# A change to a kernel

A Trainium2 kernel in Tile. Each change is traced through the code before it is run; then its result is given, and at the end why.

## The inputs

From the reference program:

~~~python
D_MODEL = 1024
BATCH = 1
SEQ = 256
DEPTH = 1
PLE_DIM = 256
EPS = 1e-6
SSD_HEADS = 16
SSD_HEAD_DIM = 64
SSD_INNER = SSD_HEADS * SSD_HEAD_DIM
SSD_GROUPS = 2
SSD_STATE = 64
SSD_CONV = 4
SSD_CHUNK = 128
SSD_CONV_CH = SSD_INNER + 2 * SSD_GROUPS * SSD_STATE
ATT_HEADS = 16
ATT_HEAD_DIM = 64
ATT_INNER = ATT_HEADS * ATT_HEAD_DIM
MOBA_BLOCK = 256
MOBA_TOPK = 3
MOBA_QCHUNK = 16
ROPE_THETA = 10000.0
IN_SPLITS = (SSD_INNER, SSD_CONV_CH, SSD_HEADS, ATT_INNER, ATT_INNER, ATT_INNER, D_MODEL, D_MODEL)
IN_WIDTH = 7440
N_GROUPS = 4
EXPERTS_PER_GROUP = 8
TOPK_IN_GROUP = 2
D_EXPERT = 256
kernel_name = "hybrid_ssd_moba_hiermoe_block"
~~~

The reference program's inputs, by name, type and shape:

~~~text
x: float32 [1, 256, 1024]
p: float32 [1, 1, 256, 256]
positions: int32 [1, 256]
attn_norm_w: float32 [1, 1024]
w_in: float32 [1, 1024, 7440]
conv_w: float32 [1, 4, 1280]
conv_b: float32 [1, 1280]
dt_bias: float32 [1, 16]
a_log: float32 [1, 16]
d_skip: float32 [1, 16]
ssd_norm_w: float32 [1, 1024]
w_ssd_out: float32 [1, 1024, 1024]
w_attn_out: float32 [1, 1024, 1024]
w_out: float32 [1, 1024, 1024]
moe_norm_w: float32 [1, 1024]
w_router_group: float32 [1, 1024, 4]
b_router_group: float32 [1, 4]
w_router_expert: float32 [1, 1024, 32]
b_router_expert: float32 [1, 32]
w_exp_gate: float32 [1, 4, 8, 1024, 256]
w_exp_up: float32 [1, 4, 8, 1024, 256]
w_exp_down: float32 [1, 4, 8, 256, 1024]
ple_norm_w: float32 [1, 1024]
w_ple: float32 [1, 256, 1024]
w_ple_gate: float32 [1, 1024, 1024]
final_norm_w: float32 [1024]
~~~

## The kernel

This version passes the check below. Parts that the changes do not touch are left out, as marked.

~~~python
from collections import deque
import numpy as np
import concourse.bass as bass
import concourse.tile as tile
from concourse import mybir
from concourse.bass import ds
F32 = mybir.dt.float32
F32R = mybir.dt.float32r
BF16 = mybir.dt.bfloat16
I32 = mybir.dt.int32
U32 = mybir.dt.uint32
AF = mybir.ActivationFunctionType
OP = mybir.AluOpType
AX = mybir.AxisListType
ET = mybir.EngineType
PSUM = bass.MemoryType.PSUM
DRAM = bass.MemoryType.DRAM
P = 128
D = 1024
S = 256
NT = S // P
NK = D // P
NE = 32
CAP = 32
PREFETCH = {100: 4, 108: 1, 130: 4, 140: 2, 150: 2, 158: 1, 168: 1, 170: 1, 171: 5}
SPLIT_AHEAD = 2
SPLIT_UNTIL = 32
LOAD_AHEAD = 4
LOAD_UNTIL = 26
NPRE = 25
FIRST = 1
SCORES_FIRST = 200
NT1 = ((6, 0), (7, 0))
OUT_ACT = 384
GU_ORDER = {(7, 1): ((0, 1, 2), (3,))}
EARLY_SPLITS = 5
SPLIT_FIRST = 260
PLE_AT = 72
EMBED_AT = 6
MAXOV = 16
EPS = 1e-6
NPAGE = 26
NQUART = 4
BIG = -1.0e30
MAGIC = 12582912.0
IN_CHUNKS = (
# ... lines 47 to 52 left out
def columns(widths):
    at, o = {}, 0
    for n, w in widths:
        at[n] = (o, w)
        o += w
    return at, o
CST, CSTW = columns((("slot1", 32), ("io32", 32), ("gid", 32), ("io16", 16), ("eid", 1), ("r32", 8)))
PAR, PARW = columns((("mnw", 8), ("pnw", 8), ("br", 36), ("even", 8)))
EARLY, EARLYW = columns((("triu", 128), ("zero", 128), ("cmask", 128), ("ones", 128), ("invf", 32),
                         ("cw", 40), ("cb", 10), ("snw", 8), ("dskip", 8), ("alog", 16), ("dtb", 16)))
CSAW = EARLY["cw"][0]
# ... lines 64 to 67 left out
    parts = []
    e = -2
    for _ in range(6):
# ... lines 71 to 76 left out
def split_row_blocks(w, cols):
    out = []
    for c0, cw in cols:
        for h in range(2):
            out.append(w[h * 512:(h + 1) * 512, c0:c0 + cw].reshape(4, P, cw).transpose(1, 0, 2).reshape(-1))
    return np.concatenate(out)
def rows_apart(w):
    e, r, c = w.shape
    return np.ascontiguousarray(w.reshape(e, r // P, P, c).transpose(0, 2, 1, 3)).reshape(e, r, c)
def feature_cols(v):
    return v.reshape(-1, P).T
def halves_apart(w):
    e, r, c = w.shape
    return np.ascontiguousarray(w.reshape(e, 2, P, 2, c // 2).transpose(0, 2, 3, 1, 4)).reshape(e, 2 * r, c // 2)
# ... lines 91 to 95 left out
    def put(n, v):
        m, d = (CST, c) if n in CST else (EARLY, ca)
        d[:, m[n][0]:m[n][0] + m[n][1]] = v
# ... lines 99 to 148 left out
def build(tc, nc, A, out):
    from contextlib import ExitStack
    with ExitStack() as ctx:
        ctx.enter_context(tc.manual_schedule(engines={ET.SP}))
        emit(ctx, tc, nc, A, out)
def emit(ctx, tc, nc, A, out):
    V, SC, PE, G, SP = nc.vector, nc.scalar, nc.tensor, nc.gpsimd, nc.sync
    kp = ctx.enter_context(tc.tile_pool(name="keep", bufs=1))
    sm = ctx.enter_context(tc.tile_pool(name="small", bufs=2))
    pgp = ctx.enter_context(tc.tile_pool(name="pages", bufs=NPAGE))
    qp = ctx.enter_context(tc.tile_pool(name="quarter", bufs=NQUART))
    psp = ctx.enter_context(tc.tile_pool(name="psum", bufs=1, space=PSUM))
    drp = ctx.enter_context(tc.tile_pool(name="dram", bufs=1, space=DRAM))
    def pg(shape, name, dt=F32):
        return pgp.tile([P] + shape, dt, tag="pg", name=name)
    def qt(shape, name, dt=F32):
        return qp.tile([P] + shape, dt, tag="qt", name=name)
    def acc(name, n=2):
        return [psp.tile([P, 512], F32, tag="acc", name=f"{name}_{i}", bufs=4) for i in range(n)]
    def ps1(shape, name, parts=P, dt=F32):
        return psp.tile([parts] + shape, dt, tag="s", name=name, bufs=2)
    def ps2(shape, name, parts=P, dt=F32):
        return psp.tile([parts] + shape, dt, tag="pt", name=name, bufs=1)
    def ps3(shape, name, parts=P):
        return psp.tile([parts] + shape, F32, tag="o", name=name, bufs=1)
    mm = lambda o, l, r, start, stop: PE.matmul(o, l, r, start=start, stop=stop, skip_group_check=True)
    def mmh(o, l, r, start, stop):
        with tc.high_priority(offset=FIRST):
            mm(o, l, r, start, stop)
    def late(f):
        return lambda *a, **k: tc.keep_in_program_order(f(*a, **k))
    cst = kp.tile([P, CSTW], F32, name="cst")
    par = kp.tile([P, PARW], F32, name="par")
    C = lambda n: cst[:, CST[n][0]:CST[n][0] + CST[n][1]]
    R = lambda n: par[:, PAR[n][0]:PAR[n][0] + PAR[n][1]]
    x_sb = pg([NT, D], "x_sb")
    early = pg([2048], "early")
    E_ = lambda n: early[:, EARLY[n][0]:EARLY[n][0] + EARLY[n][1]]
    eo = [EARLYW]
    def et(shape, parts=P):
        n = int(np.prod(shape))
        a = early[0:parts, eo[0]:eo[0] + n]
        eo[0] += n
        assert eo[0] <= 2048
        if len(shape) == 1:
            return a
        names = "abcd"[:len(shape)]
        return a.rearrange(f"p ({' '.join(names)}) -> p {' '.join(names)}", **dict(zip(names, shape)))
    xn = pg([NT, D], "xn")
    ident = kp.tile([P, P], F32, name="ident")
# ... lines 199 to 203 left out
    def spread(row, ones, name):
        for c, o in enumerate(acc(name)):
            mm(o, ones, row[0:1, 512 * c:512 * c + 512], True, True)
            SC.copy(row[:, 512 * c:512 * c + 512], o)
# ... lines 208 to 221 left out
    def w_load(b):
        n, h, src, off, cw = blocks[b]
        t = pg([4, cw], f"wr{b}")
        raws[b] = t
        tf = t.rearrange("p k c -> p (k c)")
        for o, n in ((0, 2 * cw), (2 * cw, 2 * cw)) if b == 0 else ((0, 4 * cw),):
            SP.dma_start(tf[:, o:o + n], bass.AP(tensor=A[src].tensor, offset=A[src].offset + off + o,
                                                 ap=[[4 * cw, P], [1, n]]))
    def split(hi, lo, raw, pieces, scales=None):
        n = raw.shape[1]
        if scales is not None:
            for i in range(n):
                sc = scales[:, i:i + 1]
                SC.activation(hi[:, i], raw[:, i], AF.Copy, scale=sc)
                V.scalar_tensor_tensor(lo[:, i], raw[:, i], sc, hi[:, i].bitcast(F32), op0=OP.mult, op1=OP.subtract)
            return
        st = n // pieces
        for i in range(pieces):
            split_rows(hi, lo, raw, slice(i * st, (i + 1) * st))
    def split_rows(hi, lo, raw, s):
        SC.copy(hi[:, s], raw[:, s])
        V.tensor_tensor(lo[:, s], raw[:, s], hi[:, s].bitcast(F32), op=OP.subtract)
    def w_split(b):
        cw = blocks[b][4]
        his[b], los[b] = pg([4, cw], f"wh{b}", F32R), pg([4, cw], f"wl{b}", F32R)
        with tc.high_priority(offset=SPLIT_FIRST if b > 2 else 1):
            split(his[b], los[b], raws.pop(b), 2)
# ... lines 249 to 251 left out
    pos_i = kp.tile([P, NT], I32, name="pos_i")
    rank_c = kp.tile([P, 2 * P], BF16, name="rank_c")
# ... lines 254 to 256 left out
    mhalf = kp.tile([P, 4], F32, name="mhalf")
    G.memset(xn[0:1, 1, 0:P], 1.0)
    G.memset(mhalf, -0.5)
    def rms_inv(ss, n, scale, eps, name, E=V):
        v = sm.tile([P, n], F32, name="v" + name, tag="rv")
        r = sm.tile([P, n], F32, name="r" + name, tag="rr")
        E.tensor_scalar(v, ss, scale, eps, op0=OP.mult, op1=OP.add)
        G.tensor_tensor(r, v, mhalf[:, 0:n], op=OP.pow)
        return r
    hT_hi, hT_lo = pg([NK, S], "hT_hi", F32R), pg([NK, S], "hT_lo", F32R)
    inv1 = {}
    def norm_factor(t):
        if t == 0:
            ss = sm.tile([P, 2], F32, name="ss0")
# ... lines 271 to 273 left out
            tot = sm.tile([P, 1], F32, name="tot0")
            V.tensor_tensor(tot, ss[:, 0:1], ss[:, 1:2], op=OP.add)
        else:
# ... lines 277 to 279 left out
            tot = sm.tile([P, 1], F32, name="tot1")
            SC.activation(pg([D], "sq1"), x_sb[:, t, :], AF.Square, accum_out=tot)
        inv1[t] = rms_inv(tot, 1, 1.0 / D, EPS, f"a{t}")
    def norm_scale(t):
        for j in range(2):
            s = slice(512 * j, 512 * j + 512)
            if t:
                SC.activation(xn[:, t, s], xn[:, t, s], AF.Copy, scale=inv1[t])
            else:
                V.scalar_tensor_tensor(xn[:, t, s], x_sb[:, t, s], inv1[t], anb[:, s], op0=OP.mult, op1=OP.mult)
    def norm_transpose(t, j, between=lambda: None):
        ts_ = slice(t * P, (t + 1) * P)
        pt = ps1([4, P], f"hTp{t}{j}")
        for k4 in range(4):
            k = 4 * j + k4
            PE.transpose(pt[:, k4, :], xn[:, t, k * P:(k + 1) * P], ident)
        between()
        ks = slice(4 * j, 4 * j + 4)
        SC.copy(hT_hi[:, ks, ts_], pt)
        V.tensor_tensor(hT_lo[:, ks, ts_], pt, hT_hi[:, ks, ts_].bitcast(F32), op=OP.subtract)
    start = tc.manual_schedule(engines={ET.PE, ET.Activation, ET.DVE})
    start.__enter__()
    def row_splits(b):
        his[b], los[b] = (pg([4, blocks[b][4]], f"w{i}{b}", F32R) for i in "hl")
        rows = iter(range(4))
        def some_rows():
            i = next(rows)
            split_rows(his[b], los[b], raws[b], slice(i, i + 1))
            if i == 3:
                raws.pop(b)
        return some_rows
# ... lines 311 to 320 left out
    CW = lambda tap, f: cwh[:, tap * 10 + f:tap * 10 + f + 1]
    CB = lambda f: cwh[:, 40 + f:41 + f]
    trig = {}
    def emit_trig():
        W = NT * 32
        work = pg([2048], "trig")
# ... lines 327 to 331 left out
        posf = sm.tile([P, NT], F32, name="posf", tag="posf")
# ... lines 333 to 340 left out
        V.tensor_scalar(rd, pr, MAGIC, MAGIC, op0=OP.add, op1=OP.subtract)
        V.tensor_tensor(pr, pr, rd, op=OP.subtract)
# ... lines 343 to 345 left out
        V.tensor_scalar(r2, q, MAGIC, MAGIC, op0=OP.add, op1=OP.subtract)
        V.tensor_tensor(q, q, r2, op=OP.subtract)
# ... lines 348 to 355 left out
    T = {}
# ... lines 357 to 398 left out
    def ensure(b, ahead=None):
        if ahead is None:
            ahead = SPLIT_AHEAD if b < SPLIT_UNTIL else 1
        while splitted[0] <= min(b + ahead, len(blocks) - 1):
            while loaded[0] <= min(splitted[0] + (LOAD_AHEAD if b < LOAD_UNTIL else 1), len(blocks) - 1):
                w_load(loaded[0])
                loaded[0] += 1
            w_split(splitted[0])
            splitted[0] += 1
    def conv_silu(ps, raw, u, f0, nf, name):
        for i in range(nf // 2):
            SC.copy(raw[:, 2 * i:2 * i + 2], ps[i])
        for f in range(nf):
            SC.activation(u[:, f, :], ps[f // 2][:, f % 2, :], AF.Identity, scale=CW(3, f0 + f), bias=CB(f0 + f))
        for f in range(nf):
            for d in (1, 2, 3):
                V.scalar_tensor_tensor(u[:, f, d:S], raw[:, f, 0:S - d], CW(3 - d, f0 + f), u[:, f, d:S],
                                       op0=OP.mult, op1=OP.add)
        SC.activation(raw, u, AF.Tanh)
        V.scalar_tensor_tensor(u, raw, 1.0, u, op0=OP.add, op1=OP.mult)
    def ev_bc():
        ssd_s = pg([4, 512], "ssd_s")
        T["ssd_s"] = ssd_s
        raw = ssd_s[:, 0].rearrange("p (f s) -> p f s", f=2)
        T["bc"] = ssd_s[:, 1].rearrange("p (f s) -> p f s", f=2)
        conv_silu(T.pop("ps_bc"), raw, T["bc"], 8, 2, "bc")
    def ev_x(c):
        if c == 0:
            T["xraw"] = pg([NK, S], "xraw")
            T["xs"] = pg([NK, S], "xsT")
        s = slice(4 * c, 4 * c + 4)
        conv_silu(T.pop(f"ps_x{c}"), T["xraw"][:, s], T["xs"][:, s], 4 * c, 4, f"x{c}")
        if c == 1:
            T.pop("xraw")
# ... lines 433 to 450 left out
    def ev_z(c):
        ps = T.pop(f"ps_z{c}")
        if c == 0:
            T["gz"] = pg([NK, S], "gz")
        for i in range(2):
            g = T["gz"][:, 4 * c + 2 * i:4 * c + 2 * i + 2]
            SC.activation(g, ps[i], AF.Tanh, scale=0.5)
            V.scalar_tensor_tensor(g, g, 1.0, ps[i], op0=OP.add, op1=OP.mult)
    def ev_g(n, c):
        ps = T.pop(f"ps_{n}{c}")
        if c == 0:
            T["t" + n] = pg([NK, S], "t" + n)
        for i in range(2):
            SC.activation(T["t" + n][:, 4 * c + 2 * i:4 * c + 2 * i + 2], ps[i], AF.Tanh, scale=0.5)
# ... lines 465 to 470 left out
        SC.activation(u, ab, AF.Exp, scale=-1.0)
        V.tensor_scalar(d, u, 2.0, None, op0=OP.add)
        V.reciprocal(d, d)
        V.tensor_tensor(s, u, d, op=OP.mult)
        V.tensor_tensor(z, s, s, op=OP.mult)
# ... lines 476 to 478 left out
        V.scalar_tensor_tensor(q, q, 2.0, s, op0=OP.add, op1=OP.mult)
# ... lines 480 to 486 left out
    def ssd():
# ... lines 488 to 505 left out
        scr = drp.tile([16, NT, P], F32, name="scr")
        SP.dma_start(scr, acT)
        LT = []
# ... lines 509 to 538 left out
        XC = pg([NT, D], "XC")
# ... lines 540 to 561 left out
        for _ in range(4):
# ... lines 563 to 583 left out
    def ssd_norm():
# ... lines 585 to 595 left out
        sc_ = sm.tile([P, 4], F32, name="ssqc", bufs=1)
        V.tensor_copy(sc_.rearrange("p (g t) -> p g t", g=2), pss[:, :, :, 0])
        inv = rms_inv(sc_, 4, 1.0 / 512, 4 * EPS, "ssd")
        for _ in range(3):
# ... lines 600 to 638 left out
    def attention():
# ... lines 640 to 642 left out
        def scores(f):
# ... lines 644 to 653 left out
            m, nm, su = (sm.tile([P, 4], F32, name=f"{n}{f}", tag=n, bufs=3) for n in ("m", "nm", "su"))
# ... lines 655 to 671 left out
        def trans(h):
            pt = ps2([3, P], f"eT{h}")
            for j in range(3):
                PE.transpose(pt[:, j, :], ex[h][:, j * P:(j + 1) * P], ident)
            (SC.copy if h % 2 else V.tensor_copy)(ex[h].rearrange("p (a b) -> p a b", a=3), pt)
# ... lines 677 to 702 left out
    EW = {}
    PG_ORDER = [(0, 0), (0, 1), (1, 0), (1, 1)]
    pgraw, tail = [], {}
    nload = [0]
    def expert_load(e, w):
        if w[0] == "d":
            if w != "d1":
                EW["d", e] = pg([4, 512], f"wd{e}")
            r = slice(2 * int(w[1]), 2 * int(w[1]) + 2) if w[1:] else slice(0, 4)
            SP.dma_start(EW["d", e][:, r], A["w_d"][e].rearrange("(p r) d -> p r d", r=4)[:, r])
        else:
            t = pg([NK, 256], f"w{w}{e}")
            SP.dma_start(t, A["w_" + w][e].rearrange("(p k) f -> p k f", k=NK))
            EW[w, e] = t
    def ple_load():
        tail["wple"] = pg([2, D], "wple")
        SP.dma_start(tail["wple"], A["w_ple"].rearrange("(k p) d -> p k d", p=P))
    def rows_load():
        page = pg([D + 2 * NT * 256], "rows")
        tail["pin"] = page[:, 0:NT * 256].rearrange("p (t f) -> p t f", t=NT)
        SP.dma_start(tail["pin"], A["p"].rearrange("(t p) f -> p t f", p=P))
        tail["fnw"] = page[:, NT * 256:NT * 256 + D]
        SP.dma_start(tail["fnw"][0:1], A["fnw"])
        tail["pT"] = page[:, NT * 256 + D:].rearrange("p (k s) -> p k s", k=2)
        G.memset(tail["pT"][0:1, 0, 0:P], 1.0)
    def ple_gate_load(kh, c):
        raw = pg([4, 512], f"pgr{kh}{c}")
        SP.dma_start(raw.rearrange("p k c -> p (k c)"),
                     bass.AP(tensor=A["w_pg"].tensor, offset=A["w_pg"].offset + (2 * c + kh) * P * 2048,
                             ap=[[2048, P], [1, 2048]]))
        pgraw.append(raw)
    queue = deque((expert_load, 4 * q + j, w) for q in range(NE // 4) for w in "gud" for j in range(4))
    for _ in range(4):
        queue.pop()
    queue.extend((expert_load, NE - 4 + j, w) for w in ("d0", "d1") for j in range(4))
    queue.insert(PLE_AT, (ple_load,))
    queue.insert(PLE_AT, (rows_load,))
    queue.extend((ple_gate_load, kh, c) for kh, c in PG_ORDER[:2])
    def prefetch(n):
        for _ in range(min(n, len(queue))):
            f, *a = queue.popleft()
            f(*a)
            nload[0] += 1
    sides = deque()
    def step(n=1):
        for _ in range(n):
            while sides:
                try:
                    next(sides[0])
                    break
                except StopIteration:
                    sides.popleft()
    step_no = [0]
    PRE = PREFETCH
    def tick():
        step()
        step_no[0] += 1
        prefetch(PRE.get(step_no[0], 0))
    def run(gen):
        for _ in gen:
            tick()
    b = 0
    T["dtv"] = kp.tile([P, NT, 16], F32, name="dtv")
# ... lines 766 to 854 left out
    lg = kp.tile([P, NT, 40], F32, name="lg")
    G.memset(lg[:, :, 4:8], BIG)
    mk = kp.tile([P, NT, NE], BF16, name="mk")
    comb = kp.tile([P, NT, NE], F32, name="comb")
    rk1 = kp.tile([P, NT, NE], F32, name="rk1")
    fac = kp.tile([P, NT, 2], F32, name="fac")
    nov_i = kp.tile([1, 1], I32, name="nov")
    def tn(shape, name, dt=F32, bufs=2):
        return sm.tile([P] + shape, dt, name=name, tag=name.rstrip("01"), bufs=bufs)
    half = lambda c: slice(512 * c, 512 * c + 512)
    ssm = [kp.tile([P, 2 + t], F32, name=f"ssm{t}") for t in range(NT)]
    xmT, plg, invm, top = {}, {}, {}, {}
    def x_mid(t, a, n):
        s = slice(a, a + n)
        V.scalar_tensor_tensor(x_sb[:, t, s], psos[t, a][:, 0:n], 0.5, x_sb[:, t, s],
                               op0=OP.mult, op1=OP.add)
    def x_square(t, a, n, i):
        SC.activation(qt([n], f"sqm{t}{i}"), x_sb[:, t, a:a + n], AF.Square, accum_out=ssm[t][:, i:i + 1])
    def x_trans(t, k0, n):
        pt = ps1([n, P], f"xmT{t}{k0}")
        for i in range(n):
            PE.transpose(pt[:, i, :], x_sb[:, t, (k0 + i) * P:(k0 + i + 1) * P], ident)
        xT = qt([n, P], f"xmTs{t}{k0}")
        SC.copy(xT, pt)
        for i in range(n):
            xmT[t, k0 + i] = xT[:, i]
    def x_logits(t, ks):
        if ks[0] == 0:
            plg[t] = (ps2 if t else ps3)([64], f"plg{t}")
        for k in ks:
            mm(plg[t], xmT.pop((t, k)), wrw[:, k, :], k == 0, k == NK - 1)
    def x_inv(t):
        sst = tn([1], f"sst{t}")
        V.tensor_reduce(sst, ssm[t], axis=AX.X, op=OP.add)
        invm[t] = rms_inv(sst, 1, 1.0 / D, EPS, f"m{t}")
    def x_fac(t):
        V.tensor_scalar(fac[:, t, 0:1], invm[t], 0.5, None, op0=OP.mult)
        V.scalar_tensor_tensor(fac[:, t, 1:2], invm[t], 0.5, invm[t], op0=OP.mult, op1=OP.mult)
# ... lines 893 to 916 left out
    def rank(t):
        prk = (ps2 if t else ps3)([NE], f"prk{t}")
        if t:
            mm(prk, onesb, mk[:, 0, :], True, False)
        mm(prk, trisb, mk[:, t, :], t == 0, True)
        V.scalar_tensor_tensor(rk1[:, t, :], prk, 1.0, mk[:, t, :], op0=OP.add, op1=OP.mult)
    def combine(t):
        g8, e8, oh1, oh2 = top[t]
        ng = tn([1], f"ng{t}")
        V.tensor_scalar(ng, g8[:, 0:1], -1.0, None, op0=OP.mult)
        d2 = tn([1], f"dd{t}")
        V.tensor_tensor(d2, e8[:, 1:2], e8[:, 0:1], op=OP.subtract)
        ge, gs = tn([4], f"ge{t}"), tn([1], f"gs{t}")
        SC.activation(ge, lg[:, t, 0:4], AF.Exp, bias=ng, accum_out=gs)
        SC.activation(d2, d2, AF.Exp)
        yield
        V.tensor_tensor(oh2, mk[:, t, :], oh1, op=OP.subtract)
        yield
        x_fac(t)
        yield
        V.scalar_tensor_tensor(gs, d2, 1.0, gs, op0=OP.add, op1=OP.mult)
        yield
        V.reciprocal(gs, gs)
        V.scalar_tensor_tensor(oh2, oh2, d2, oh1, op0=OP.mult, op1=OP.add)
        yield
        V.tensor_scalar(comb[:, t, :], oh2, gs, None, op0=OP.mult)
    def weave(*gens):
        gens = list(gens)
        while gens:
            for g in list(gens):
                try:
                    next(g)
                except StopIteration:
                    gens.remove(g)
    def count_rounds():
        pc = ps3([1], "ocount", parts=NE)
        for t in range(NT):
            mm(pc, mk[:, t, :], onesb[:, 0:1], t == 0, t == NT - 1)
        cnt, more, total = tn([1], "ocn0")[0:NE], tn([8], "omore", BF16, 1)[0:NE], tn([1], "ototal", F32, 1)[0:1]
        V.tensor_copy(cnt, pc)
        yield
        V.tensor_scalar(more, C("r32")[0:NE], cnt, None, op0=OP.is_lt)
        yield
        pm = ps3([8], "omorep", parts=1)
        mm(pm, onesb[0:NE, 0:1], more, True, True)
        for _ in range(4):
            yield
        V.tensor_reduce(total, pm, axis=AX.X, op=OP.add)
        yield
        V.tensor_copy(nov_i, total)
        yield
    def select(sel, q, t):
        V.tensor_tensor(sel[:, t], rk1[:, t, 4 * q:4 * q + 4, None].to_broadcast([P, 4, CAP]),
                        C("slot1")[:, None, :].to_broadcast([P, 4, CAP]), op=OP.is_equal)
    def new_sel(q):
        return sm.tile([P, NT, 4, CAP], F32, name=f"sel{q}", tag="sel", bufs=2)
    def flat(sel, t):
        return sel[:, t].rearrange("p e c -> p (e c)")
    def gather_tiles(n, name):
        return [a[:, 0:4 * n].rearrange("p (k n) -> p k n", k=4) for a in acc("gat" + name)]
    def gather_mm(pgts, t, rhs):
        for k in range(NK):
            mm(pgts[k // 4][:, k % 4, :], x_sb[:, t, k * P:(k + 1) * P], rhs, t + k % 4 == 0, t == NT - 1)
    def gather_out(dst, pgts, ks, E):
        k, n = ks[0], len(ks)
        o = pgts[k // 4][:, k % 4:k % 4 + n]
        if E is V:
            V.tensor_tensor(dst(k, k + n), o, R("mnw")[:, k:k + n, None].to_broadcast(list(o.shape)), op=OP.mult)
        else:
            for i in range(n):
                SC.activation(dst(k + i, k + i + 1)[:, 0], o[:, i], AF.Copy, scale=R("mnw")[:, k + i:k + i + 1])
    hTg = {}
    middle = tc.manual_schedule(engines={ET.PE, ET.Activation, ET.DVE, ET.Pool})
    middle.__enter__()
    ensure(b + 2), ensure(b + 3)
    out_proj(1, 0, 0, 512, range(4))
# ... lines 993 to 1008 left out
    for _ in range(5):
# ... lines 1010 to 1017 left out
    out_proj(1, 1, 768, 256, (2, 3))
    his.pop(b + 3), los.pop(b + 3)
    mT = None
    x_mid(1, 768, 256)
# ... lines 1022 to 1026 left out
    x_logits(1, range(3, 8))
    sel = new_sel(0)
    select(sel, 0, 0)
    weave(choose(1))
    pgts = gather_tiles(P, "0")
    gather_mm(pgts, 0, flat(sel, 0))
    rank(1)
    select(sel, 0, 1)
    hT0 = [qt([4, P], f"hTg0{i}") for i in range(2)]
    gather_mm(pgts, 1, flat(sel, 1))
    weave(combine(0))
    for k in (0, 4):
        gather_out(lambda a, b: hT0[a // 4][:, a % 4:a % 4 + b - a], pgts, (k, k + 1), V)
        gather_out(lambda a, b: hT0[a // 4][:, a % 4:a % 4 + b - a], pgts, (k + 2, k + 3), SC)
    hTg[0] = (lambda k: hT0[k // 4][:, k % 4]), sel
    weave(combine(1))
    prefetch(NPRE - nload[0])
    middle.__exit__(None, None, None)
    for _ in count_rounds():
        pass
    pgts = psos = wrw = None
    def gather(dst, rhs_of, n, name, E=V):
        pgts = gather_tiles(n, name)
        for t in range(NT):
            gather_mm(pgts, t, rhs_of(t))
        gather_out(dst, pgts, range(4), V)
        gather_out(dst, pgts, range(4, 8), E)
    def gather_quad(q):
        if q == 1 or q % 2 == 0:
            hTg["page"] = pg([NK, 256], f"hTg{q}")
        g, sel = hTg["page"][:, :, P * (q % 2):P * (q % 2) + P], new_sel(q)
        for t in range(NT):
            select(sel, q, t)
        gather(lambda a, b: g[:, a:b], lambda t: flat(sel, t), P, str(q), SC)
        hTg[q] = (lambda k: g[:, k]), sel
    def factors(sel, n, name):
        pf = ps3([2], "pf" + name, parts=n)
        for t in range(NT):
            mm(pf, sel(t), fac[:, t, :], t == 0, t == NT - 1)
        f = sm.tile([P, 2], F32, name="f" + name, tag="f", bufs=2)
        V.tensor_copy(f[0:n], pf)
        return f
    def hidden(pgu, f, n, name, filler=lambda: None):
        hq = qt([512], "hq" + name)
        hd = hq[:, 0:256]
        SC.activation(hd[0:n], pgu[:, 0:256], AF.Tanh, scale=f[0:n, 0:1])
        V.scalar_tensor_tensor(hd[0:n], hd[0:n], 1.0, pgu[:, 0:256], op0=OP.add, op1=OP.mult)
        V.scalar_tensor_tensor(hd[0:n], hd[0:n], f[0:n, 1:2], pgu[:, 256:512], op0=OP.mult, op1=OP.mult)
        filler()
        pt = ps2([2, n], "hdT" + name)
        for c in range(2):
            PE.transpose(pt[:, c, :], hd[0:n, c * P:(c + 1) * P], ident[0:n, 0:n])
        hT = hq[:, 256:512].rearrange("p (c n) -> p c n", c=2)
        SC.copy(hT[:, :, 0:n], pt)
        return hT
    def weights_T(sq, sw, n, name):
        pw = ps2([NT, P], "swT" + name, parts=n)
        for t in range(NT):
            PE.transpose(pw[:, t, :], sq[:, t * n:(t + 1) * n], ident)
        sw = sw.rearrange("p (t n) -> p t n", t=NT)
        SC.copy(sw[0:n], pw)
        return sw
    ys = []
    def scatter(sw, y, n, name):
        before = ys[0] if ys else x_sb
        if not ys:
            ys.append(pg([NT, D], "y_sb"))
        for t in range(NT):
            for c, po in enumerate(acc(f"sca{name}{t}")):
                s = slice(512 * c, 512 * c + 512)
                mm(po, sw[0:n, t, :], y[c][0:n], True, True)
                V.tensor_tensor(ys[0][:, t, s], before[:, t, s], po, op=OP.add)
    def combine_weights(q, sel):
        sq = qt([512], f"selw{q}")
        for t in range(NT):
            V.tensor_tensor(sq[:, t * P:(t + 1) * P].rearrange("p (e c) -> p e c", e=4), sel[:, t],
                            comb[:, t, 4 * q:4 * q + 4, None].to_broadcast([P, 4, CAP]), op=OP.mult)
        sw = weights_T(sq, sq[:, 256:512], P, str(q))
        return sw, factors(lambda t: flat(sel, t), P, str(q))
    def down(q, n, py, hT):
        for c in range(2):
            for j in range(4):
                mm(py[n][32 * j:32 * j + 32, :], hT[:, c, 32 * j:32 * j + 32],
                   EW["d", 4 * q + j][:, 2 * n + c, :], c == 0, c == 1)
        if n:
            for j in range(4):
                EW.pop(("d", 4 * q + j))
    def quad(q, filler=lambda: None):
        if q:
            gather_quad(q)
        g, sel = hTg.pop(q)
        if q % 2:
            hTg.pop("page")
        es = range(4 * q, 4 * q + 4)
        pgu = ps1([512], f"gu{q}")
        for i, w in enumerate("gu"):
            if (q, i) == (7, 1):
                sw, f = combine_weights(q, sel)
            for js in GU_ORDER.get((q, i), ((0, 1, 2, 3),)):
                for k in range(NK):
                    for j in js:
                        mm(pgu[32 * j:32 * j + 32, 256 * i:256 * i + 256], g(k)[:, 32 * j:32 * j + 32],
                           EW[w, 4 * q + j][:, k, :], k == 0, k == NK - 1)
                for j in js:
                    EW.pop((w, 4 * q + j))
                prefetch(len(js) - (q == 0))
        if q == 0:
            g = None
            hT0.clear()
        if q < 7:
            sw, f = combine_weights(q, sel)
        hT = hidden(pgu, f, P, str(q), filler)
        if q == 7:
            return sw, hT
        py = acc(f"py{q}")
        down(q, 0, py, hT), down(q, 1, py, hT)
        prefetch(4)
        y = [qt([512], f"ye{q}{c}") for c in range(2)]
        for c in range(2):
            (V.tensor_copy if c else SC.copy)(y[c], py[c])
        scatter(sw, y, P, str(q))
    def overflow_rounds():
        nov = nc.values_load(nov_i, min_val=0, max_val=MAXOV - 1,
                             skip_runtime_bounds_check_because="512 choices fill at most 15 rounds beyond the first")
        with tc.For_i(0, nov, 1) as it:
            work = qt([512], "owork")
            pc = ps2([1], "ocnt", parts=NE)
            for t in range(NT):
                mm(pc, mk[:, t, :], onesb[:, 0:1], t == 0, t == NT - 1)
            ind = work[0:NE, 0:8]
            cnt = tn([1], "ocn1")[0:NE]
            V.tensor_copy(cnt, pc)
# ... lines 1159 to 1161 left out
            V.tensor_copy(extb, ext)
            pb = ps2([1], "obase", parts=NE)
            mm(pb, trisb[0:NE, 0:NE], extb, True, True)
            base = tn([1], "obs")[0:NE]
            V.tensor_copy(base, pb)
            posr = work[0:NE, 8:16]
            V.tensor_scalar(posr, C("io16")[0:NE, 0:8], base, None, op0=OP.add)
            oh = work[0:NE, 128:128 + 8 * MAXOV].rearrange("p (r i) -> p r i", r=8)
            V.tensor_tensor(oh, C("io16")[0:NE, None, :].to_broadcast([NE, 8, MAXOV]),
                            posr[:, :, None].to_broadcast([NE, 8, MAXOV]), op=OP.is_equal)
# ... lines 1172 to 1179 left out
            mm(pl, onesb[0:NE, :], rhsb, True, True)
            lst = work[:, 64:64 + 2 * MAXOV]
            V.tensor_copy(lst, pl)
            lsi = work[0:1, 16:16 + 2 * MAXOV].bitcast(I32)
            V.tensor_copy(lsi, pl[0:1, :])
            e = nc.values_load(lsi[0:1, ds(it, 1)], engines=[ET.SP, ET.DVE], min_val=0, max_val=NE - 1,
                               skip_runtime_bounds_check_because="an index of an expert")
            cur = sm.tile([P, NT, 2], F32, name="ocur", bufs=1)
            off = sm.tile([P, 1], F32, name="ooff", bufs=1)
            V.tensor_copy(off, lst[:, ds(it + MAXOV, 1)])
            V.tensor_copy(cur[:, :, 0:1], rk1[:, :, ds(e, 1)])
            V.tensor_copy(cur[:, :, 1:2], comb[:, :, ds(e, 1)])
            so = work[:, 128:128 + NT * CAP].rearrange("p (t c) -> p t c", t=NT)
            slots = work[:, 96:96 + CAP]
            V.tensor_scalar(slots, C("slot1"), off, None, op0=OP.add)
            for t in range(NT):
                V.tensor_scalar(so[:, t], slots, cur[:, t, 0:1], None, op0=OP.is_equal)
                V.tensor_scalar(work[:, 192 + t * CAP:192 + (t + 1) * CAP], so[:, t], cur[:, t, 1:2], None, op0=OP.mult)
            g = qt([NK, CAP], "ohTg")
            gather(lambda a, b: g[:, a:b], lambda t: so[:, t], CAP, "o")
            pgu = ps1([512], "guo", parts=CAP)
            for i, w in enumerate(("w_g", "w_u")):
                for k2 in range(0, NK, 2):
                    ow = qt([2, 256], f"o{w}{k2}")
                    SP.dma_start(ow, A[w][ds(e, 1)].rearrange("a (p k) f -> p (a k) f", k=NK)[:, k2:k2 + 2, :])
                    for k in range(2):
                        mm(pgu[:, 256 * i:256 * i + 256], g[:, k2 + k, :], ow[:, k, :], k2 + k == 0, k2 + k == NK - 1)
            g = ow = None
            sw = weights_T(work[:, 192:192 + NT * CAP], work[:, 256:512], CAP, "o")
            f = factors(lambda t: so[:, t], CAP, "o")
            hT = hidden(pgu, f, CAP, "o")
            for n in range(2):
                s = slice(512 * n, 512 * n + 512)
                py = ps1([512], f"pyo{n}", parts=CAP)
                for c in range(2):
                    ow = qt([512], f"owd{n}{c}")
                    SP.dma_start(ow, A["w_d"][ds(e, 1)].rearrange("a (p r) d -> p (a r) d", r=4)[:, 2 * n + c, :])
                    mm(py, hT[:, c, 0:CAP], ow, c == 0, c == 1)
                ow = None
                y = qt([512], f"yo{n}")
                SC.copy(y[0:CAP], py)
                for t in range(NT):
                    po = acc(f"scao{n}{t}", 1)[0]
                    mm(po, sw[0:CAP, t, :], y[0:CAP], True, True)
                    V.tensor_tensor(ys[0][:, t, s], ys[0][:, t, s], po, op=OP.add)
    half = lambda c: slice(512 * c, 512 * c + 512)
    pe_ = {}
    def embed():
        pin, wple, pT = tail["pin"], tail.pop("wple"), tail["pT"]
        spread(tail["fnw"], pT[0:1, 0, 0:P], "fnw")
        ppt = ps2([2, S], "ppT")
        for k in range(2):
            for t in range(NT):
                PE.transpose(ppt[:, k, t * P:(t + 1) * P], pin[:, t, k * P:(k + 1) * P], ident)
        SC.copy(pT, ppt)
        pe_[0] = pg([NT, D], "pemb")
        for t in range(NT):
            for c in range(2):
                pp = acc(f"pp{t}{c}", 1)[0]
                for k in range(2):
                    mm(pp, pT[:, k, t * P:(t + 1) * P], wple[:, k, half(c)], k == 0, k == 1)
# ... lines 1241 to 1247 left out
    y_sb = ys[0]
    pe_ = pe_[0]
    end = tc.manual_schedule(engines={ET.PE, ET.Activation, ET.DVE, ET.Pool})
    end.__enter__()
    po = {}
    def scatter7(t, c):
        po[t, c] = acc(f"sca7{t}{c}", 1)[0]
        mm(po[t, c], sw[:, t, :], y[c], True, True)
    def add7(t, c):
        V.tensor_tensor(y_sb[:, t, half(c)], y_sb[:, t, half(c)], po.pop((t, c)), op=OP.add)
    x3_hi, x3_lo = pg([NK, S], "x3_hi", F32R), pg([NK, S], "x3_lo", F32R)
    def x3_T(t, j):
        pt = ps1([4, P], f"x3T{t}{j}")
        for k4 in range(4):
            k = 4 * j + k4
            PE.transpose(pt[:, k4, :], y_sb[:, t, k * P:(k + 1) * P], ident)
        d = (slice(None), slice(4 * j, 4 * j + 4), slice(t * P, (t + 1) * P))
        return d, pt
    def x3_out(d, pt):
        SC.copy(x3_hi[d], pt)
        V.tensor_tensor(x3_lo[d], pt, x3_hi[d].bitcast(F32), op=OP.subtract)
    gw = {}
    def gate_hi(kh, c, rows):
        if (kh, c) not in gw:
            gw[kh, c] = [pg([4, 512], f"pg{i}{kh}{c}", F32R) for i in "hl"]
        raw = pgraw[PG_ORDER.index((kh, c))]
        for i in rows:
            SC.activation(gw[kh, c][0][:, i], raw[:, i], AF.Copy, scale=R("pnw")[:, 4 * kh + i:4 * kh + i + 1])
    def gate_lo(kh, c, rows):
        hi, lo = gw[kh, c]
        raw = pgraw[PG_ORDER.index((kh, c))]
        for i in rows:
            sc = R("pnw")[:, 4 * kh + i:4 * kh + i + 1]
            V.scalar_tensor_tensor(lo[:, i], raw[:, i], sc, hi[:, i].bitcast(F32), op0=OP.mult, op1=OP.subtract)
    def gate_rows(kh, c, rows):
        gate_hi(kh, c, rows)
        gate_lo(kh, c, rows)
    pgate = {}
    def ple_gate(t, a, n, kh, passes=((0, 1, 2),)):
        if (t, a) not in pgate:
            pgate[t, a] = acc(f"pgate{t}{a}", 1)[0] if a < 768 else ps3([512], "pgateq")
        o = pgate[t, a][:, 0:n]
        ts_, s = slice(t * P, (t + 1) * P), slice(a % 512, a % 512 + n)
        hi, lo = gw[kh, a // 512]
        for ps in passes:
            for k4 in range(4):
                k = 4 * kh + k4
                for p in ps:
                    mm(o, (x3_lo if p == 1 else x3_hi)[:, k, ts_], (lo if p == 2 else hi)[:, k4, s],
                       k == p == 0, k == NK - 1 and p == 2)
    inv3 = {}
    def inverse3(t):
        ss = tn([1], f"ss3{t}")
        SC.activation(junk[:, t], y_sb[:, t, :], AF.Square, accum_out=ss)
        inv = rms_inv(ss, 1, 1.0 / D, EPS, f"p{t}")
        inv3[t] = tn([1], f"hinv{t}")
        V.tensor_scalar(inv3[t], inv, 0.5, None, op0=OP.mult)
    fnw = tail["fnw"]
    fin, ssf, fac3 = {}, {}, {}
    def gated(t, a, n):
        if t not in fin:
            fin[t], ssf[t] = pg([2, D], f"fin{t}"), []
        SC.activation(fin[t][:, 0, a:a + n], pgate[t, a][:, 0:n], AF.Tanh, scale=inv3[t])
    def add_gated(t, a, n, between=lambda: None):
        s = slice(a, a + n)
        th = fin[t][:, 0, s]
        V.scalar_tensor_tensor(th, th, 1.0, pe_[:, t, s], op0=OP.add, op1=OP.mult)
        between()
        V.tensor_tensor(y_sb[:, t, s], y_sb[:, t, s], th, op=OP.add)
    def squares(t, a, n):
        s = slice(a, a + n)
        ssf[t].append(tn([1], f"ssf{t}{a}", F32, 1))
        SC.activation(fin[t][:, 0, s], y_sb[:, t, s], AF.Square, accum_out=ssf[t][-1])
    def mean_square(t, i):
        u = tn([1], f"vf{t}{i}")
        V.tensor_scalar(u, ssf[t][i], 1.0 / D, fac3[t] if i else EPS, op0=OP.mult, op1=OP.add)
        fac3[t] = u
    def out_factor(t):
        r = tn([1], f"rf{t}")
        G.tensor_tensor(r, fac3[t], mhalf[:, 0:1], op=OP.pow)
        return r
    def times_fnw(t, a, n, E):
        s = slice(a, a + n)
        E.tensor_tensor(fin[t][:, 1, s], y_sb[:, t, s], fnw[:, s], op=OP.mult)
    def put_out(t, inv):
        for s in (slice(0, OUT_ACT), slice(OUT_ACT, D)):
            o = fin[t][:, 0, s]
            if s.start:
                V.tensor_scalar(o, fin[t][:, 1, s], inv, None, op0=OP.mult)
            else:
                SC.activation(o, fin[t][:, 1, s], AF.Copy, scale=inv)
            SP.dma_start(out[t * P:(t + 1) * P, s], o)
    sw, hT = quad(7)
    py = acc("py7")
    y = [qt([512], f"ye7{c}") for c in range(2)]
    for c in range(2):
        down(7, c, py, hT)
        (V.tensor_copy if c else SC.copy)(y[c], py[c])
        for t in range(NT):
            scatter7(t, c)
            add7(t, c)
    hT = None
    gate_hi(0, 0, range(4))
    end.__exit__(None, None, None)
    sw = y = None
    overflow_rounds()
    ple_gate_load(*PG_ORDER[2]), ple_gate_load(*PG_ORDER[3])
    end = tc.manual_schedule(engines={ET.PE, ET.Activation, ET.DVE, ET.Pool})
    end.__enter__()
    d00 = x3_T(0, 0)
    d10 = x3_T(1, 0)
    x3_out(*d00)
    gate_lo(0, 0, (0, 1))
    x3_out(*d10)
    gate_lo(0, 0, (2, 3))
    gate_hi(0, 1, range(4))
    ple_gate(0, 0, 512, 0, ((0, 1), (2,)))
    d01 = x3_T(0, 1)
    ple_gate(1, 0, 512, 0, ((0, 2), (1,)))
    d11 = x3_T(1, 1)
    gate_lo(0, 1, (0, 1))
    x3_out(*d01)
    gate_lo(0, 1, (2, 3))
    ple_gate(0, 512, 512, 0)
    x3_out(*d11)
    ple_gate(1, 512, 256, 0), ple_gate(1, 768, 256, 0)
    gate_rows(1, 0, range(4))
# ... lines 1375 to 1408 left out
def kernel(**inputs):
    import concourse.bacc as bacc
    from concourse.bass_utils import run_bass_kernel_spmd
    nc = bacc.Bacc("TRN2", target_bir_lowering=False, num_devices=1, dynamic_dma_scratch_size=128)
    arrays = lay_out(inputs)
    aps = {n: nc.dram_tensor("in_" + n, v.shape, mybir.dt.from_np(v.dtype), kind="ExternalInput").ap()
           for n, v in arrays.items()}
    out = nc.dram_tensor("out", (S, D), F32, kind="ExternalOutput").ap()
    with tile.TileContext(nc, schedule_with_timeline_sim=True) as tc:
        build(tc, nc, aps, out)
    r = run_bass_kernel_spmd(nc, [{"in_" + n: np.ascontiguousarray(v) for n, v in arrays.items()}], core_ids=[0])
    return r.results[0]["out"].reshape(1, S, D)
~~~

## The check

Each version is built for the chip and then run in the instruction-level simulator with its race detector on. The run must end, and the outputs must be finite and agree with the reference within bounds. A version can fail by a data race, a semaphore race, a deadlock, NaN or inf, wrong values, a read of memory that it has not written, or a refusal by the build. The simulator fills memory that was never written with NaN and refuses most reads of bytes that still belong to an earlier tile. Tile gives a tile its slot at its first write; tiles of one tag take their slots in the order in which the code first writes them, while other ready work may be reordered; a deadlock over slots is found when the kernel is built. The race detector takes semaphore waits and drains, with what follows from them, as order. Queue order serves between TensorE's matmuls and transposes, except in the row-tile case below; on another engine it does not order a compute instruction's write after an earlier compute instruction's read, whatever the distance. It also counts as data races, when nothing orders them, two engines on one PSUM bank and 32-partition quadrant, reads included; two matmuls from different row tiles of one tiling mode into one bank and quadrant; and two Pool instructions in which different Q7 cores both read or both write the same 16 partitions, the cores being counted from each operand's start partition. A wait on an engine's compute instruction covers its earlier compute instructions. Most reads of SBUF or PSUM bytes last written under another tensor's name are refused, padding included.

## Change 1, to the kernel above

~~~diff
--- before.py
+++ after.py
@@ -27,12 +27,11 @@
 SPLIT_UNTIL = 32
 LOAD_AHEAD = 4
 LOAD_UNTIL = 26
-NPRE = 25
+NPRE = 24
 FIRST = 1
 SCORES_FIRST = 200
 NT1 = ((6, 0), (7, 0))
 OUT_ACT = 384
-GU_ORDER = {(7, 1): ((0, 1, 2), (3,))}
 EARLY_SPLITS = 5
 SPLIT_FIRST = 260
 PLE_AT = 72
@@ -711,9 +710,10 @@
             r = slice(2 * int(w[1]), 2 * int(w[1]) + 2) if w[1:] else slice(0, 4)
             SP.dma_start(EW["d", e][:, r], A["w_d"][e].rearrange("(p r) d -> p r d", r=4)[:, r])
         else:
-            t = pg([NK, 256], f"w{w}{e}")
-            SP.dma_start(t, A["w_" + w][e].rearrange("(p k) f -> p k f", k=NK))
-            EW[w, e] = t
+            if w[1:] != "1":
+                EW[w[0], e] = pg([NK, 256], f"w{w[0]}{e}")
+            r = slice(4 * int(w[1]), 4 * int(w[1]) + 4) if w[1:] else slice(0, NK)
+            SP.dma_start(EW[w[0], e][:, r], A["w_" + w[0]][e].rearrange("(p k) f -> p k f", k=NK)[:, r])
     def ple_load():
         tail["wple"] = pg([2, D], "wple")
         SP.dma_start(tail["wple"], A["w_ple"].rearrange("(k p) d -> p k d", p=P))
@@ -732,12 +732,12 @@
                              ap=[[2048, P], [1, 2048]]))
         pgraw.append(raw)
     queue = deque((expert_load, 4 * q + j, w) for q in range(NE // 4) for w in "gud" for j in range(4))
-    for _ in range(4):
+    for _ in range(8):
         queue.pop()
-    queue.extend((expert_load, NE - 4 + j, w) for w in ("d0", "d1") for j in range(4))
+    queue.extend((expert_load, NE - 4 + j, w) for w in ("u0", "u1", "d0", "d1") for j in range(4))
     queue.insert(PLE_AT, (ple_load,))
     queue.insert(PLE_AT, (rows_load,))
-    queue.extend((ple_gate_load, kh, c) for kh, c in PG_ORDER[:2])
+    queue.extend((ple_gate_load, kh, c) for kh, c in PG_ORDER)
     def prefetch(n):
         for _ in range(min(n, len(queue))):
             f, *a = queue.popleft()
@@ -959,8 +959,7 @@
         yield
         pm = ps3([8], "omorep", parts=1)
         mm(pm, onesb[0:NE, 0:1], more, True, True)
-        for _ in range(4):
-            yield
+        yield
         V.tensor_reduce(total, pm, axis=AX.X, op=OP.add)
         yield
         V.tensor_copy(nov_i, total)
@@ -974,8 +973,8 @@
         return sel[:, t].rearrange("p e c -> p (e c)")
     def gather_tiles(n, name):
         return [a[:, 0:4 * n].rearrange("p (k n) -> p k n", k=4) for a in acc("gat" + name)]
-    def gather_mm(pgts, t, rhs):
-        for k in range(NK):
+    def gather_mm(pgts, t, rhs, ks=range(NK)):
+        for k in ks:
             mm(pgts[k // 4][:, k % 4, :], x_sb[:, t, k * P:(k + 1) * P], rhs, t + k % 4 == 0, t == NT - 1)
     def gather_out(dst, pgts, ks, E):
         k, n = ks[0], len(ks)
@@ -1033,7 +1032,12 @@
     rank(1)
     select(sel, 0, 1)
     hT0 = [qt([4, P], f"hTg0{i}") for i in range(2)]
-    gather_mm(pgts, 1, flat(sel, 1))
+    count = count_rounds()
+    next(count), next(count)
+    gather_mm(pgts, 1, flat(sel, 1), range(4))
+    next(count)
+    gather_mm(pgts, 1, flat(sel, 1), range(4, 8))
+    weave(count)
     weave(combine(0))
     for k in (0, 4):
         gather_out(lambda a, b: hT0[a // 4][:, a % 4:a % 4 + b - a], pgts, (k, k + 1), V)
@@ -1042,8 +1046,7 @@
     weave(combine(1))
     prefetch(NPRE - nload[0])
     middle.__exit__(None, None, None)
-    for _ in count_rounds():
-        pass
+    count = None
     pgts = psos = wrw = None
     def gather(dst, rhs_of, n, name, E=V):
         pgts = gather_tiles(n, name)
@@ -1066,13 +1069,12 @@
         f = sm.tile([P, 2], F32, name="f" + name, tag="f", bufs=2)
         V.tensor_copy(f[0:n], pf)
         return f
-    def hidden(pgu, f, n, name, filler=lambda: None):
-        hq = qt([512], "hq" + name)
+    def hidden(pgu, f, n, name, hq=None):
+        hq = qt([512], "hq" + name) if hq is None else hq
         hd = hq[:, 0:256]
         SC.activation(hd[0:n], pgu[:, 0:256], AF.Tanh, scale=f[0:n, 0:1])
         V.scalar_tensor_tensor(hd[0:n], hd[0:n], 1.0, pgu[:, 0:256], op0=OP.add, op1=OP.mult)
         V.scalar_tensor_tensor(hd[0:n], hd[0:n], f[0:n, 1:2], pgu[:, 256:512], op0=OP.mult, op1=OP.mult)
-        filler()
         pt = ps2([2, n], "hdT" + name)
         for c in range(2):
             PE.transpose(pt[:, c, :], hd[0:n, c * P:(c + 1) * P], ident[0:n, 0:n])
@@ -1087,15 +1089,16 @@
         SC.copy(sw[0:n], pw)
         return sw
     ys = []
+    def first_sums():
+        ys.append(pg([NT, D], "y_sb"))
+        for t in range(NT):
+            SC.copy(ys[0][:, t], x_sb[:, t])
     def scatter(sw, y, n, name):
-        before = ys[0] if ys else x_sb
-        if not ys:
-            ys.append(pg([NT, D], "y_sb"))
         for t in range(NT):
             for c, po in enumerate(acc(f"sca{name}{t}")):
                 s = slice(512 * c, 512 * c + 512)
                 mm(po, sw[0:n, t, :], y[c][0:n], True, True)
-                V.tensor_tensor(ys[0][:, t, s], before[:, t, s], po, op=OP.add)
+                V.tensor_tensor(ys[0][:, t, s], ys[0][:, t, s], po, op=OP.add)
     def combine_weights(q, sel):
         sq = qt([512], f"selw{q}")
         for t in range(NT):
@@ -1111,7 +1114,7 @@
         if n:
             for j in range(4):
                 EW.pop(("d", 4 * q + j))
-    def quad(q, filler=lambda: None):
+    def quad(q):
         if q:
             gather_quad(q)
         g, sel = hTg.pop(q)
@@ -1122,20 +1125,24 @@
         for i, w in enumerate("gu"):
             if (q, i) == (7, 1):
                 sw, f = combine_weights(q, sel)
-            for js in GU_ORDER.get((q, i), ((0, 1, 2, 3),)):
-                for k in range(NK):
-                    for j in js:
-                        mm(pgu[32 * j:32 * j + 32, 256 * i:256 * i + 256], g(k)[:, 32 * j:32 * j + 32],
-                           EW[w, 4 * q + j][:, k, :], k == 0, k == NK - 1)
-                for j in js:
-                    EW.pop((w, 4 * q + j))
-                prefetch(len(js) - (q == 0))
+            for k in range(NK):
+                for j in range(4):
+                    mm(pgu[32 * j:32 * j + 32, 256 * i:256 * i + 256], g(k)[:, 32 * j:32 * j + 32],
+                       EW[w, 4 * q + j][:, k, :], k == 0, k == NK - 1)
+            for j in range(4):
+                EW.pop((w, 4 * q + j))
+            if (q, i) == (0, 0):
+                first_sums()
+                overflow_rounds()
+                prefetch(4)
+            else:
+                prefetch(4 - (q == 0))
         if q == 0:
             g = None
             hT0.clear()
         if q < 7:
             sw, f = combine_weights(q, sel)
-        hT = hidden(pgu, f, P, str(q), filler)
+        hT = hidden(pgu, f, P, str(q))
         if q == 7:
             return sw, hT
         py = acc(f"py{q}")
@@ -1148,8 +1155,10 @@
     def overflow_rounds():
         nov = nc.values_load(nov_i, min_val=0, max_val=MAXOV - 1,
                              skip_runtime_bounds_check_because="512 choices fill at most 15 rounds beyond the first")
+        page = pg([4, 512], "opage")
         with tc.For_i(0, nov, 1) as it:
-            work = qt([512], "owork")
+            work, hq, y = (page[:, i] for i in range(3))
+            g = page[:, 3, 0:256].rearrange("p (k c) -> p k c", k=NK)
             pc = ps2([1], "ocnt", parts=NE)
             for t in range(NT):
                 mm(pc, mk[:, t, :], onesb[:, 0:1], t == 0, t == NT - 1)
@@ -1195,7 +1204,6 @@
             for t in range(NT):
                 V.tensor_scalar(so[:, t], slots, cur[:, t, 0:1], None, op0=OP.is_equal)
                 V.tensor_scalar(work[:, 192 + t * CAP:192 + (t + 1) * CAP], so[:, t], cur[:, t, 1:2], None, op0=OP.mult)
-            g = qt([NK, CAP], "ohTg")
             gather(lambda a, b: g[:, a:b], lambda t: so[:, t], CAP, "o")
             pgu = ps1([512], "guo", parts=CAP)
             for i, w in enumerate(("w_g", "w_u")):
@@ -1204,10 +1212,10 @@
                     SP.dma_start(ow, A[w][ds(e, 1)].rearrange("a (p k) f -> p (a k) f", k=NK)[:, k2:k2 + 2, :])
                     for k in range(2):
                         mm(pgu[:, 256 * i:256 * i + 256], g[:, k2 + k, :], ow[:, k, :], k2 + k == 0, k2 + k == NK - 1)
-            g = ow = None
+            ow = None
             sw = weights_T(work[:, 192:192 + NT * CAP], work[:, 256:512], CAP, "o")
             f = factors(lambda t: so[:, t], CAP, "o")
-            hT = hidden(pgu, f, CAP, "o")
+            hT = hidden(pgu, f, CAP, "o", hq)
             for n in range(2):
                 s = slice(512 * n, 512 * n + 512)
                 py = ps1([512], f"pyo{n}", parts=CAP)
@@ -1216,7 +1224,6 @@
                     SP.dma_start(ow, A["w_d"][ds(e, 1)].rearrange("a (p r) d -> p (a r) d", r=4)[:, 2 * n + c, :])
                     mm(py, hT[:, c, 0:CAP], ow, c == 0, c == 1)
                 ow = None
-                y = qt([512], f"yo{n}")
                 SC.copy(y[0:CAP], py)
                 for t in range(NT):
                     po = acc(f"scao{n}{t}", 1)[0]
@@ -1340,26 +1347,29 @@
     sw, hT = quad(7)
     py = acc("py7")
     y = [qt([512], f"ye7{c}") for c in range(2)]
-    for c in range(2):
-        down(7, c, py, hT)
-        (V.tensor_copy if c else SC.copy)(y[c], py[c])
-        for t in range(NT):
-            scatter7(t, c)
-            add7(t, c)
-    hT = None
-    gate_hi(0, 0, range(4))
-    end.__exit__(None, None, None)
-    sw = y = None
-    overflow_rounds()
-    ple_gate_load(*PG_ORDER[2]), ple_gate_load(*PG_ORDER[3])
-    end = tc.manual_schedule(engines={ET.PE, ET.Activation, ET.DVE, ET.Pool})
-    end.__enter__()
+    def y7(c):
+        SC.copy(y[c][:, 0:256], py[c][:, 0:256])
+        V.tensor_copy(y[c][:, 256:512], py[c][:, 256:512])
+    down(7, 0, py, hT)
+    y7(0)
+    for t in range(NT):
+        scatter7(t, 0)
+        add7(t, 0)
+    down(7, 1, py, hT)
     d00 = x3_T(0, 0)
     d10 = x3_T(1, 0)
+    y7(1)
     x3_out(*d00)
+    gate_hi(0, 0, (0, 1))
+    for t in range(NT):
+        scatter7(t, 1)
+    x3_out(*d10)
+    gate_hi(0, 0, (2, 3))
     gate_lo(0, 0, (0, 1))
-    x3_out(*d10)
+    for t in range(NT):
+        add7(t, 1)
     gate_lo(0, 0, (2, 3))
+    hT = sw = y = py = None
     gate_hi(0, 1, range(4))
     ple_gate(0, 0, 512, 0, ((0, 1), (2,)))
     d01 = x3_T(0, 1)
~~~

### Trace

1. The hunks, in the diff's order:
- `NPRE` goes from 25 to 24 and `GU_ORDER` is removed (page tag "pg", 26 slots).
- `expert_load` accepts "u0" and "u1", each half of the `NK` rows of one page.
- The queue drops 8 items instead of 4, appends u0, u1, d0, d1, and takes all four gate loads.
- `count_rounds` has one yield where there were four. `gather_mm` takes `ks`.
- The count is woven into `middle` (PSUM tag "o", `nov_i`).
- `hidden` loses `filler` and takes `hq`.
- `first_sums` copies `x_sb` into `y_sb`, and `scatter` adds onto `y_sb`.
- `quad(0)` calls `first_sums` and `overflow_rounds` between its g and u halves.
- - `overflow_rounds` uses one page, "opage", in place of five "qt" tiles.
- The tail is interleaved, with `y7` splitting each `y` copy over ScalarE and VectorE. The second exit and entry of `end` go.

2. Queue count. The queue is 96 - 8 + 16 + 2 + 4 = 110 items. The two inserts at 72 give: quads 0-6 at 0-85, g7 at 86-89, u0 90-93, u1 94-97, d0 98-101, d1 102-105, gates 106-109. Prefetches are 24, then 4+3+4 = 11 in quad 0 (35), then 12 a quad: 95 after quad 5, 107 after quad 6. Three loads are left after quad 6. Every u1 is issued in quad 6, before quad 7 reads it, and each `EW["u", e]` exists from "u0". For "g", `w[1:]` is empty, so a page is made and `r = slice(0, NK)`. The keys agree with `EW[w, 4 * q + j]`.

3. Page slots. Before quad 0: 24 loads and `x_sb`, 25. `y_sb` is the 26th. `opage` is created after `EW.pop` of four g pages whose matmuls are already issued, so it takes one of those. `prefetch(4)` then wants 20 + 4 + `x_sb` + `y_sb` = 26, with `opage` done. After u: 20 + 3 + 2 = 25, and `hTg1` makes 26. After quad 5, 95 items are 94 pages (one u1 makes none), less 72 used: 22 + 2 = 24, room for "pemb" and the next `hTg` page. Near the end: rows, 4 gates, `y_sb`, "pemb", `x_sb`, 2 of x3, 8 of `gw`, 2 `fin`, about 20. These counts fit.

4. Quarter slots. Through the loop, in the code's order, `hT0` holds two of four, because u still reads it. What else asks? `work`, `hq`, `y` and `g` now lie in `opage`; only `ow` is a quarter tile, and inside the body two slots suffice to alternate. The loop's DMAs wait on nothing after the loop.

5. PSUM tag "s", 2 slots. `gu0` is open across the loop, since the u half writes its columns 256:512 later. Inside, `guo`, `pyo0` and `pyo1` must share the other slot. The name `pgu` still refers to `guo` when `pyo0` is written; does that block? In the passing `count_rounds`, `pc` is a live local when `pm` needs the only slot of tag "o", and `pc` and `pb` do the same on tag "pt". So a release follows the accessors, not the name. `guo` is last read in `hidden`, before `pyo0`. Allocation is also not strict rotation, as `x_sb` outlives hundreds of pages. One slot serves.

6. Accumulation of `gu0`. The u half starts with k == 0, which clears written-bits over bank × quadrant; the Trainium skill, on the PSUM page, says the data stays. The g half is complete by then, so nothing is overwritten. The loop's matmuls go to other banks.

7. Views of `opage`. `page[:, i]` is [128, 512]; `g` is 256 columns as 8 × 32; `hq[:, 256:512]` splits as c = 2, n = 128. Reads by bytes: `work` is written as before (lines 1159-1161 and 1172-1179 are left out), `hd[0:32]` precedes its transpose, `y[0:CAP]` precedes its matmul, and `g` is filled for k = 0..7 by `gather_out`. All of it carries one tensor name. First write is inside the loop although the tile is created before it: each trip writes before it reads, and the back edge is a full barrier, so a second trip's writes follow the first's reads. With `nov` = 0 nothing reads it.

8. What the early overflow reads. `rk1` for both t comes from `rank`, `comb` and `fac` from `combine`, all inside `middle`. `nov_i` is written by `weave(count)`. `ys[0]` is written by `SC.copy` for both t before the loop adds. `x_sb` is final after `x_mid`. Quad 0's `scatter` now adds to `ys[0]`, which holds `x_sb`: the same sum in another order.

9. Could the woven count lock the in-order queues? TensorE: gather t=0, prk1, pc, gather k 0-3 at t=1, pm, gather k 4-7. VectorE: `rk1`, `select`, copy of `cnt`, `more`, then `total`, `nov_i`. pm waits for `more`, which waits for pc, which is earlier. `gather_mm` on range(4) and range(4, 8) splits exactly at the two banks, and start falls at k % 4 == 0, t = 0. No cycle.

10. `y7`: ScalarE reads `py[c][:, 0:256]` and VectorE reads 256:512 of one bank. The Trainium skill's PSUM page says such reads collide even at different columns. Tile serializes same-bank accesses of two engines within a tensor, so a wait stands between them; `gather_out` by V and SC on one `pgts` bank rests on the same tracking.

11. Tail, tag "acc", 4 slots. First writes: py0, sca7 (0,0), (1,0), py1, then (0,1) in py0's slot after `y7(0)`, (1,1) after `add7(0, 0)`. `pgate` (0,0) and (1,0) take the slots of (1,0) and py1; (0,512) and (1,512) wait for `add7(t, 1)`, which VectorE reaches without needing them.

12. Tail queues. TensorE's `x3_T(0, 0)` and `x3_T(1, 0)` read columns 0:512, complete after `add7(t, 0)`. `scatter7(t, 1)` waits for `y7(1)`, which waits for `down(7, 1)`, earlier on TensorE. VectorE's `gate_lo` rows 0,1 follow `gate_hi` rows 0,1 on ScalarE, and rows 2,3 likewise. `x3_T(0, 1)` reads 512:1024 only after `add7(t, 1)`. Two "s" slots hold d00 and d10, and d01 waits for `x3_out(*d00)`. The names set to None are not used by the printed lines afterwards.

13. Removed pieces. `quad` no longer takes `filler`; its calls for q < 7 are in left-out lines, so their arguments cannot be checked, and the printed call is `quad(7)`. `overflow_rounds` sits in `quad(0)`, after `middle.__exit__`, so only SP's manual order surrounds it, as before. The surviving `end` entry covers the whole tail.

14. Weighing: no printed line gives a fault. The riskiest new access is the loop's use of tag "s" beside the open `gu0`, closed by release after the last accessor as `pc` and `pm` show. Next is `opage`'s first write within the loop, closed by a slot freed once the g half's matmuls are done. A pass is forecast, with what remains of the doubt on a deadlock over slots.

Verdict before the run: it passes the check (chance of passing: 79 in 100).

### Result

The version deadlocked.

~~~text
DeadlockException: Deadlock detected!
Tile sel2_3715 (needed by I-3716, InstTensorTensor from kernel.py::968) is waiting for a slot of tag 'sel' of pool 'small' (bufs=2); all of that tag's slots are held by sel0_3145, sel1_3545.
Tile guo_3359 (needed by I-3287, BassTileLoopBlock from kernel.py::1159) is waiting for a slot of tag 's' of pool 'psum' (bufs=2); only 1 of that tag's slots is held (by gu0_3243), but this control-flow block can't start until as many are free as its body uses.
If the tiles on a line above must be live at the same time, raise bufs= for their tag or give some of them another tag.
[cut]
~~~

## Trying a fix

The second line is the root: `gu0` holds one "s" slot of two, and the `For_i` block starts only when the body's full demand is free. The change put `overflow_rounds()` between the g and u halves, so `gu0` stays open across it. The body makes `guo`, `pyo0` and `pyo1` on "s", evidently reckoned as two slots despite their disjoint uses. `sel2` is downstream: `sel0` is still needed by `combine_weights` behind the block, and `sel1` is held too. The body must need one "s" slot; reusing `pgu` for both down products gives that and keeps the placement. The same slip threatens "qt": `hT0` holds two of four while the body makes eight `ow` pages and four more. Two fixed tiles bound it. `opage` moves inside.

~~~diff
--- before.py
+++ after.py
@@ -1156,6 +1156,6 @@
         nov = nc.values_load(nov_i, min_val=0, max_val=MAXOV - 1,
                              skip_runtime_bounds_check_because="512 choices fill at most 15 rounds beyond the first")
-        page = pg([4, 512], "opage")
         with tc.For_i(0, nov, 1) as it:
+            page = pg([4, 512], "opage")
             work, hq, y = (page[:, i] for i in range(3))
             g = page[:, 3, 0:256].rearrange("p (k c) -> p k c", k=NK)
@@ -1207,7 +1207,8 @@
             gather(lambda a, b: g[:, a:b], lambda t: so[:, t], CAP, "o")
             pgu = ps1([512], "guo", parts=CAP)
+            ows = [qt([512], f"ow{i}") for i in range(2)]
             for i, w in enumerate(("w_g", "w_u")):
                 for k2 in range(0, NK, 2):
-                    ow = qt([2, 256], f"o{w}{k2}")
+                    ow = ows[k2 // 2 % 2].rearrange("p (k f) -> p k f", k=2)
                     SP.dma_start(ow, A[w][ds(e, 1)].rearrange("a (p k) f -> p (a k) f", k=NK)[:, k2:k2 + 2, :])
                     for k in range(2):
@@ -1219,7 +1220,7 @@
             for n in range(2):
                 s = slice(512 * n, 512 * n + 512)
-                py = ps1([512], f"pyo{n}", parts=CAP)
+                py = pgu
                 for c in range(2):
-                    ow = qt([512], f"owd{n}{c}")
+                    ow = ows[c]
                     SP.dma_start(ow, A["w_d"][ds(e, 1)].rearrange("a (p r) d -> p (a r) d", r=4)[:, 2 * n + c, :])
                     mm(py, hT[:, c, 0:CAP], ow, c == 0, c == 1)
~~~

The body now makes one "s" tile beside `gu0` and two "qt" tiles beside `hT0`, so both demands fit even if counted by creation. Reuse of `pgu` waits for `hidden` and then for the copy into `y`; each `ow` rewrite waits for its matmuls. One page is free after the g pops. The "acc" slots look free at the block. The remaining risk is a later deadlock in the interleaved tail, or a left-out holder of a slot. Chance of passing: 70 in 100.

The patched version passed the check.

The run confirms that one "s" tile beside `gu0`, together with the patch's other two edits, lets the build through; the patched version was not run on a chip. The patch cures the fault but makes `guo` and both down products, and the two `ow` buffers, wait by reuse. "The same slip threatens" is unproven: the printed part of the message names no "qt" wait. The twelve `ow` are tiles, not "pages". The `opage` move was untested alone. The body's whole demand cannot be recounted here, since `pl` is made in left-out lines and its tag is not printed; that it fits rests on the pass.

## Why change 1 failed

The rule comes from the message: a control-flow block "can't start until as many are free as its body uses". A tile whose last accessors must come after the loop, and cannot be reordered ahead of it, keeps its slot out of those that are free, and the loop cannot wait for it.

In the passing kernel the loop came after quad 7, whose gate and up tile had already been read for the last time in `hidden`.

On a chip. The build stops while the instructions are being ordered, so no program exists and nothing reaches a chip.

The trace in hindsight. Step 5 visited the exact place and closed it wrongly. It said "`guo`, `pyo0` and `pyo1` must share the other slot" and "One slot serves". It took the sharing from `pc` and `pm` in `count_rounds`, which stand outside any loop.

The `pc` and `pb` pair inside the loop proves no more, because no tile of tag "pt" had to stay open across the loop. Whether the loop is admitted as a whole was never asked. In the patched version the three share one tile, so the body takes one slot of tag "s" by its printed lines.

Step 4 argued for tag "qt" in the same way, that two slots suffice to alternate; the printed message does not settle that count.

Step 14 repeated the same closure for its riskiest access, though it did leave its doubt on a slot deadlock.

Step 2 has a small slip. Through quad 5, 95 items are issued, indices 0 to 94, so the first u1, at 94, is issued in quad 5 and not in quad 6. Step 3 counts it rightly.

To carry over. When a Tile loop or other control-flow block stands between two uses of a tile that stays live, compare, for each tag of the body, the slots left free at the block's start with what the whole body uses. Slots reused one after another inside the body do not show that the block can start.
